# A change to a kernel

A Trainium2 kernel in raw Bass. Each change is traced through the code before it is run; then its result is given, and at the end why.

## The inputs

From the reference program:

~~~python
D_MODEL = 1024
BATCH = 1
SEQ = 512
DEPTH = 1
MEM_LEN = 256
CONV_WIDTH = D_MODEL // 2
CONV_K = 3
ATT_HEADS = 8
HEAD_DIM = 64
ATT_WIDTH = ATT_HEADS * HEAD_DIM
KV_GROUPS = 2
Q_PER_KV = ATT_HEADS // KV_GROUPS
KV_WIDTH = KV_GROUPS * HEAD_DIM
MIX_WIDTH = CONV_WIDTH + ATT_WIDTH
CMP_BLOCK = 32
CMP_STRIDE = 16
CMP_HIDDEN = 256
SLC_BLOCK = 64
N_SELECT = 16
WINDOW = 512
Q_BLOCK = 128
ROPE_THETA = 10000.0
X_HEADS = 4
X_HEAD_DIM = D_MODEL // X_HEADS
D_FF = -(-8 * D_MODEL // (3 * 256)) * 256
EPS = 1e-6
FORCE = 1e4
W_IN_COLS = 3 * CONV_WIDTH + ATT_WIDTH + 6 * KV_WIDTH + 3 * ATT_HEADS
GRID_W = 64
MEM_TOKENS = 256
MLSTM_HEADS = 4
MLSTM_QK_DIM = 64
MLSTM_V_DIM = 128
MLSTM_CHUNK = 64
MLSTM_CONV = 5
NA_HEADS = 8
NA_HEAD_DIM = 32
NA_WIN_ROWS = 8
NA_WIN_COLS = 16
MEM_HEADS = 4
MEM_HEAD_DIM = 64
N_BRANCH = 3
D_FF_2 = 4 * D_MODEL
MLSTM_QK_W = MLSTM_HEADS * MLSTM_QK_DIM
MLSTM_V_W = MLSTM_HEADS * MLSTM_V_DIM
NA_W = NA_HEADS * NA_HEAD_DIM
def setup_inputs(seed=0):
    out = dict(first_inputs(seed))
    for name, value in second_inputs(seed + 1).items():
        if name != "x":
            out[name + "_2"] = value
    return out
def setup_inputs(seed=0):
    import zlib
    import numpy as np
    out = dict(_drawn_inputs(seed))
    spreads = {}
    factors = {'pe_kc': 4.69,
     'conv_b_2': 8.0,
     'b_igate_2': 40.398,
     'g_mlstm_2': 3.849,
     'g_na_q_2': 8.0,
     'g_na_k_2': 8.0,
     'rpb_2': 48.682,
     'g_mem_2': 8.0,
     'g_mem_q_2': 8.0,
     'g_mem_k_2': 8.0}
    for name, (base, spread) in spreads.items():
        noise = np.random.default_rng([zlib.crc32(name.encode()), seed]).standard_normal(out[name].shape)
        drawn = base * np.exp(spread * noise) if base else spread * noise
        out[name] = __import__('jax').numpy.asarray(drawn.astype(out[name].dtype))
    for name, factor in factors.items():
        out[name] = (out[name] * factor).astype(out[name].dtype)
    return out
~~~

## The kernel

This version passes the check below. Parts that the changes do not touch are left out, as marked.

~~~python
from contextlib import ExitStack
import numpy as np
import concourse.bass as bass
from concourse import mybir
F32 = mybir.dt.float32
F32R = mybir.dt.float32r
I32 = mybir.dt.int32
ALU = mybir.AluOpType
ACT = mybir.ActivationFunctionType
X = mybir.AxisListType.X
P = 128
D, S, MEM = 1024, 512, 256
KT, ST, MT = D // P, S // P, MEM // P
# ... lines 14 to 36 left out
QUARTERS = tuple(slice(32 * i, 32 * i + 32) for i in range(4))
# ... lines 38 to 58 left out
class Plan:
# ... lines 60 to 66 left out
    def tile(self, g):
        n = len(self.tiles)
        bank = self.banks[self.turn % len(self.banks)]
        self.turn += 1
        before = self.bank_owner.get(bank)
# ... lines 72 to 75 left out
        self.tiles.append((bank, before, ranks))
        self.bank_owner[bank] = n
# ... lines 78 to 108 left out
def make_plan(a):
# ... lines 110 to 134 left out
    p.rows("vx", a["w_kv_x"], 1024, 2, 2, readers="X")
# ... lines 136 to 163 left out
    p.columns("gate2", w2, [2576 + b * D + cp * 256 for cp in range(4) for b in range(3)],
# ... lines 165 to 182 left out
        c.before = None
# ... lines 184 to 205 left out
def norm_tiles():
    out, base, scaled = [], 0, 0
    for phase, ntok, banks, kt0, gain in (
            ("x", ST, 2, 0, COL["norm_mix_pre"]), ("mem", MT, 2, 0, COL["norm_mem"]),
            ("att", ST, 1, 4, COL["norm_attn_out"]), ("hx", ST, 2, 0, COL["norm_x_pre"]),
            ("hf", ST, 2, 0, COL["norm_ffn_pre"]), ("mem2", MT, 2, 0, COL["g_mem_2"]),
# ... lines 212 to 219 left out
def program(nc, a, out):
# ... lines 221 to 230 left out
    with ExitStack() as ctx:
        def sb(name, shape, dt=F32):
            return ctx.enter_context(nc.sbuf_tensor(name, shape, dt))
        def sem(name):
            return ctx.enter_context(nc.semaphore(name))
        h = sb("h", [P, ST, D])
        xTh, xTl = sb("xT_high", [P, KT, S], F32R), sb("xT_low", [P, KT, S], F32R)
        raw = sb("raw", [P, RAW, CW])
        wh, wl = sb("w_high", [P, HL, CW], F32R), sb("w_low", [P, HL, CW], F32R)
        stage = sb("stage", [P, 2, D])
        qbuf = sb("qbuf", [P, 2, S])
        junk_at = nc.sbuf_base
        junk = sb("junk", [P, D], mybir.dt.bfloat16)
        mprob = nc.alloc_sbuf_tensor_at("mprob", [P, 2, MEM], F32, offset=junk_at)
        squares = nc.alloc_sbuf_tensor_at("squares", [P, S], F32, offset=junk_at)
        ident = sb("ident", [P, P])
        ones = sb("ones", [P, P])
        gcol = sb("gcol", [P, NCOL])
        rms = sb("rms", [P, 64])
        gates = sb("gates", [P, ST, 24])
        cmask = sb("cmask", [P, ST, NCMP])
        small = sb("small", [P, 96])
        shared = sb("share", [P, 512 + D])
        share, share2 = shared[:, 0:512], shared[:, 512:512 + D]
        eps_col = sb("eps_col", [P, 1])
        rpb_zero = sb("rpb_zero", [1, 64])
        acol = sb("acol", [P, 2, ST, 36])
        arena_bytes = 77888
        arena_at = nc.sbuf_base
        sb("arena", [P, arena_bytes // 4])
        def at(name, off, shape, dt=F32):
            size = 4
            for n in shape[1:]:
                size *= n
            assert off + size <= arena_bytes, name
            return nc.alloc_sbuf_tensor_at(name, shape, dt, offset=arena_at + off)
        zT = at("zT", 0, [P, 4, S + 2])
        bgT = at("bgT", 8256, [P, 4, S])
        memTh, memTl = at("memT_high", 0, [P, KT, MEM], F32R), at("memT_low", 8192, [P, KT, MEM], F32R)
        fk, fv = (at("blocks_k", 16448, [P, CMP // 2, GROUPS * NCMP]),
# ... lines 271 to 277 stand in the diff
        ynat = at("ynat", 32832, [P, ST, D])
        qxT = at("qxT", 32832, [P, KT, S])
        yatt = at("yatt", 53312, [P, ST, S])
        cdiag = nc.alloc_sbuf_tensor_at("conv_scale", [P, ST, P], F32, offset=junk_at)
        yconv = at("y_conv", 69696, [P, 4, S])
        qn = at("qn", 53312, [P, 2, S])
        qrot = at("qrot", 57408, [P, 2, S])
        mem_nat = at("mem_nat", 61504, [P, MT, D])
        xprob, xprobT = at("xprob", 53312, [P, 2, MEM]), at("xprobT", 55360, [P, MT, S])
        oxTh, oxTl = at("oxT_high", 0, [P, KT, S], F32R), at("oxT_low", 16448, [P, KT, S], F32R)
        silu = at("silu", 53312, [P, 2, S])
        o = 61504
        hidk = at("hidk", o, [P, 2, GROUPS * NCMP])
        hidv = at("hidv", o + 512, [P, 2, GROUPS, 4, 32])
        vbd = at("vbd", o + 2560, [P, GROUPS, 4, HD])
        scb = at("scb", o + 4608, [P, 8, NCMP])
        pc = at("pc", o + 5632, [P, 2, 8, 32])
        pcT = at("pcT", o + 7680, [P, 2, P])
        kcn, kcr = at("kcn", o + 8704, [32, P]), at("kcr", o + 9216, [32, P])
        kcT = at("kcT", o + 9728, [P, 32])
        cosT, sinT = at("cosT", o + 9856, [P, 5, HD]), at("sinT", o + 11136, [P, 5, HD])
        w2k, w2v = at("w2k", o + 12416, [P, 2, HD]), at("w2v", o + 12928, [P, 2, HD])
        peT = at("peT", o + 13440, [P, 2, CMP])
        posf = at("posf", o + 13696, [P, 5])
        posi = at("posi", o + 13728, [P, 5], I32)
        invf = at("invf", o + 13760, [P, 32])
        ang = at("ang", 24640, [P, 5, 32])
        angk = at("angk", 25280, [P, 5, 32])
        rows_in = at("rows_in", 25920, [NCOL, P])
        pe_in = at("pe_in", 26560, [CMP, 2, 2, HD])
        rtmp = at("rtmp", o, [P, 2, S])
        gnat = [at("gain_natural", 49216, [P, D]), shared[:, 0:D]]
# ... lines 310 to 316 left out
        qmT, kmT = at("qmT", 32832, [P, 2, S]), at("kmT", 36928, [P, 2, MEM])
        memkv = at("memkv", 38976, [P, MT, S])
# ... lines 319 to 321 left out
        mem_nat2 = at("mem_nat2", 61504, [P, MT, D])
        qkT = at("qkT", 55360, [P, 4, S])
        qkc = at("qkc", 63552, [P, 4, S + 4])
        mem2Th, mem2Tl = at("mem2T_high", 69696, [P, KT, MEM], F32R), at("mem2T_low", 61504, [P, KT, MEM], F32R)
        memkv_early = at("memkv_early", 57408, [P, MT, S])
# ... lines 327 to 330 left out
        inner_bias = [stage[:, hd // 4, 256 * (hd % 4):256 * (hd % 4) + 256] for hd in range(NH)]
# ... lines 332 to 334 left out
        hm_square = stage[:, 0, 0:S]
        nprob, nprobT = at("nprob", 63552, [P, 2, S]), at("nprobT", 67648, [P, 2, S])
        hmTh, hmTl = at("hmT_high", 0, [P, KT, S], F32R), at("hmT_low", 16448, [P, KT, S], F32R)
        yTh, yTl = at("yT_high", 32832, [P, KT, S], F32R), at("yT_low", 49216, [P, KT, S], F32R)
        sg2 = at("sg", 65600, [P, 2, 3, S])
        sg_third = stage[:, 1, :].rearrange("p (b s) -> p b s", b=2)
# ... lines 341 to 351 left out
        bank = [ctx.enter_context(nc.psum_tensor(f"bank{i}", [P, S], F32)) for i in range(8)]
        TB, SB = (bank[4], bank[5]), (bank[6], bank[7])
        QB = (bank[6], bank[7], bank[0], bank[1])
        hidT = [t[:, 0:2 * 64].rearrange("p (m j) -> p m j", m=2)[:, :, 0:GROUPS * NCMP] for t in SB]
        mscore, mturn = TB[1][:, 0:MEM], TB[1][:, MEM:2 * MEM]
        mout = [bank[2][:, 2 * (LV + 1):2 * (LV + 1) + P], bank[3][:, 2 * (LV + 1):2 * (LV + 1) + P]]
# ... lines 358 to 365 left out
        act_chain, dve_chain, pool_chain = sem("act_chain"), sem("dve_chain"), sem("pool_chain")
# ... lines 367 to 377 left out
        y_added, conv_inv, conv_bc = sem("y_added"), sem("conv_inverse"), sem("conv_scale_spread")
        qn_in, rot_ready, rot_tr, qkT_ready = sem("qn_in"), sem("rot_ready"), sem("rot_transposed"), sem("qkT_ready")
        rope_ang, rope_sin = sem("rope_angle"), sem("rope_sine")
        conv_y, conv_sq, conv_ss, conv_rms, conv_q, conv_hi, conv_lo = (
            sem("conv_y"), sem("conv_square"), sem("conv_sum"), sem("conv_rms"), sem("conv_q"),
# ... lines 383 to 388 left out
        s_done, s_taken, s_exp, pt_done, pt_a, pt_v, pv_done, o_taken = (
            sem("s_done"), sem("s_taken"), sem("s_exp"), sem("pt_done"), sem("pt_act"), sem("pt_dve"),
            sem("pv_done"), sem("o_taken"))
# ... lines 392 to 404 left out
            sem("l_mask"), sem("l_out"), sem("l_used"))
        b_masked, a_scores, a_taken, a_exp, a_tr, a_pta, a_ptv, a_out = (
            sem("b_masked"), sem("a_scores"), sem("a_taken"), sem("a_exp"), sem("a_tr"),
            sem("a_pt_act"), sem("a_pt_dve"), sem("a_out"))
        spill_out, gate_in, gate_ready = (
            [sem("spill_even"), sem("spill_odd")], [sem("gate_in_0"), sem("gate_in_1"), sem("gate_in_2")], sem("gate_ready"))
        m_scores, m_max, m_exp, m_norm, m_tr, m_pta, m_out, m_taken, m_hi, m_lo = (
            sem("m_scores"), sem("m_max"), sem("m_exp"), sem("m_norm"), sem("m_tr"), sem("m_pt_act"),
            sem("m_out"), sem("m_taken"), sem("m_hi"), sem("m_lo"))
        a_half = sem("a_half")
        gnat_in, y_sq = sem("gain_natural_in"), sem("y_squared")
        y_q, y_hi, y_lo, out_done = sem("y_q"), sem("y_hi"), sem("y_lo"), sem("out_done")
        block = ctx.enter_context(nc.Block())
        def evacuated(eng, n):
            for r, rank in plan.tiles[n][2].items():
                eng.wait_ge({"A": dense_a, "V": dense_v, "H": hid_q, "X": vx_taken}[r], rank)
        def tile_bank(n):
            return bank[plan.tiles[n][0]]
        def used(eng, c):
            if c.ends:
                eng.wait_ge(dense_done, c.tiles[-1][0] + 1)
            else:
                eng.wait_ge(chunk_used, c.rank)
        def group_used(eng, name):
            used(eng, G[name].chunks[-1])
        gate_tiles = [(c, k) for c in G["gate2"].chunks for k in range(2)]
        H_PIECES, T_PIECES = 4, 4
        LSTM_N = [(3, 3, 3, 3)] * 6 + [(3, 3, 3, 2)] * 2
        TAIL_N = (4, 3, 3)
        A_N = [2, 2, 2, 2, 2, 1, 2, 1, 2, 0, 0, 4, 4, 3, 3, 2]
        assert 6 * H_PIECES + sum(map(sum, LSTM_N)) + sum(TAIL_N) == 8 * 16 and sum(A_N) == 8 * 4
        assert 8 * 20 + 2 * ST * T_PIECES == 8 * len(gate_tiles)
# ... lines 437 to 450 stand in the diff
            return share2[:, S * (ph % 2):S * (ph % 2) + S]
        def branch_step(s):
            return (s - 6) // 4 if s >= 6 and s % 4 == 2 else None
        STEPS = 2 * ST * PER_GROUP + 2
        def head_pieces(it):
            return pieces("qx")[16 + 4 * it:20 + 4 * it]
        def tail_piece(i):
            return lstm_piece(2 * LH) + sum(TAIL_N[:i])
        def window_piece(s):
            return tail_piece(len(TAIL_N)) + sum(A_N[:s])
        def turn_piece(j):
            return window_piece(NH * ST // 2) + j * T_PIECES
        HEADS = (0, 1, 2, 3, 8, 9, 4, 5, 6, 7)
        def head_roots(i):
            return small[:, 16 + 16 * (i % 2):32 + 16 * (i % 2)]
        def mem_item(a):
            hd, qt = a // ST, a % ST
            return slice(MD * (hd % 2), MD * (hd % 2) + MD), hd, qt * P
        def window(s):
            return 4 * (s // (4 * ST)) + s % 4, (s // 4) % ST
        EDGE = ST - 1
        def item_keys(s):
            return P if window(s)[1] == EDGE else 2 * P
        def grid_tokens(t, qt):
            view = t.rearrange("p k (r c) -> p k c r", c=GW)
            ranges = [(0, 8, 0), (56, 64, 64)] if qt == EDGE else [(16 * (EDGE - 1 - qt) + 8, 16 * (EDGE - qt) + 8, 0)]
            return [(view[:, :, a:b, ::-1][:, :, ::-1, :], o, 8 * (b - a)) for a, b, o in ranges]
        def lstm_piece(it, si=0):
            return 6 * H_PIECES + sum(map(sum, LSTM_N[:it])) + (sum(LSTM_N[it][:si]) if si else 0)
        def bc(ap, shape):
            return ap.broadcast_to(shape)
        @block.sync
        def _(sp):
# ... lines 484 to 508 left out
            before = {
# ... lines 510 to 512 left out
                "vx": lambda: post_gain("norm_mix_post", o_taken, 2 * ST),
# ... lines 514 to 532 left out
            def natural_gain(i, name, dead, count):
                sp.wait_ge(dead, count)
                sp.dma_start(gnat[i][:, :], a[name].rearrange("(o d) -> o d", o=1).broadcast_to([P, D]))\
# ... lines 536 to 539 left out
            def post_gain(name, dead, count):
                sp.wait_ge(dead, count)
                sp.dma_start(gpost[:, :], a[name].rearrange("(o d) -> o d", o=1).broadcast_to([P, D]))\
# ... lines 543 to 580 left out
            for c in plan.chunks:
# ... lines 582 to 586 left out
                if c.group.name == "gate2":
                    i = c.group.chunks.index(c)
# ... lines 589 to 628 left out
        def _(pool):
# ... lines 630 to 636 left out
            own.link(pool.memset(ones[:, :], 1.0))
# ... lines 638 to 679 left out
            for s in range(STEPS):
# ... lines 681 to 683 left out
                if SUM_STEP + 2 <= s < SUM_STEP + 4:
                    for ct in range(2 * (s - SUM_STEP - 2), 2 * (s - SUM_STEP - 2) + 2):
                        pool.wait_ge(conv_hi, ct + 1)
                        own.tell(pool.tensor_tensor(xTl[:, ct, :], qbuf[:, ct % 2, :], xTh[:, ct, :].bitcast(F32),
                                                    ALU.subtract), conv_lo)
                ph = branch_step(s)
                if ph is not None:
                    qt = ATT_ORDER[ph // 2]
                    pool.wait_ge(o_taken, ph + 1)
# ... lines 693 to 717 left out
            for it in range(2 * LH):
                d = it // LH
                off = 0
                gate_low(lstm_piece(it), sum(LSTM_N[it]))
# ... lines 722 to 732 left out
            gate_low(tail_piece(0), sum(TAIL_N))
# ... lines 734 to 765 left out
        def span(d, si):
            return sum(LSPAN[d][:si]), LSPAN[d][si], si * P if d == 0 else 0
        @block.scalar
        def _(act):
# ... lines 770 to 786 left out
            def stat(key, src, width):
                i = STATS.index(key)
# ... lines 789 to 819 left out
            def evac(group, write, between=None):
                g = G[group]
                for c in g.chunks:
                    high(c.n + 1)
                    for n, first, last, m, ks in c.tiles:
                        if last and "A" in plan.tiles[n][2]:
                            act.wait_ge(dense_done, n + 1)
                            write(g.tiles.index(n), tile_bank(n))
# ... lines 828 to 835 left out
            stat(("x", 0), h[:, 0, :], D)
            high(0)
            stat(("x", 1), h[:, 1, :], D)
            hi(ntile["x", 0])
            stat(("x", 2), h[:, 2, :], D)
            high(1)
            hi(ntile["x", 1])
            stat(("x", 3), h[:, 3, :], D)
# ... lines 844 to 861 left out
            copy_out = {"bg": lambda t, src: act.copy(bgT[:, t, :], src[:, :]),
                        "cg": lambda t, src: act.copy(zT[:, t, 2:S + 2], src[:, :]),
                        "kx": lambda t, src: act.copy(kxT[:, t, :], src[:, 0:MEM]),
                        "qx": lambda t, src: act.mul(qxT[:, t, :], src[:, :], XD ** -0.5)}
            def pieces_out(ps):
                for c, k, q in ps:
                    if k == q == 0:
                        high(c.n + 1)
                    if q == 7 and c.group.name in copy_out:
                        n = c.tiles[k][0]
                        act.wait_ge(dense_done, n + 1)
                        own.tell(copy_out[c.group.name](c.group.tiles.index(n), tile_bank(n)), dense_a)
            def conv_square(ct):
                act.wait_ge(conv_y, ct + 1)
                own.tell(act.activation(stage[:, ct // 2, (ct % 2) * S:(ct % 2) * S + S], yconv[:, ct, :],
                                        ACT.Square), conv_sq)
            def conv_root():
                own.link(act.activation(rms[:, 63:64], eps_col[:, 0:1], ACT.Sqrt))
                act.wait_ge(conv_ss, 1)
                own.tell(act.activation(small[:, 40:44], bank[3][:, 0:ST], ACT.Sqrt, bias=eps_col[:, 0:1],
                                        scale=1.0 / 512), conv_rms)
                own.link(act.activation(rms[:, 63:64], eps_col[:, 0:1], ACT.Exp))
            def conv_high(first):
                group_used(act, "xin")
                for ct in (first, first + 1):
                    act.wait_ge(conv_q, ct + 1)
                    own.tell(act.copy(xTh[:, ct, :], qbuf[:, ct % 2, :]), conv_hi)
            for c in range(ST):
                act.wait_ge(c_shift, c + 1)
                if c >= 2:
                    act.wait_ge(c_tr, c - 1)
                own.tell(act.activation(pc[:, c % 2, :, 0:NCMP], scb[:, :, :], ACT.Exp, scale=HD ** -0.5), c_exp)
                pieces_out(cmp_pieces(c))
            def att_square(i):
                act.wait_ge(y_added, 2 * i + 2)
                k = STATS.index(("att", ATT_ORDER[i]))
                own.link(act.activation(junk[:, 0:S], yatt[:, ATT_ORDER[i], :], ACT.Square, accum_out=rms[:, k:k + 1]))
            for s in range(STEPS):
                if s < len(ITEMS):
                    qt, br, t = ITEMS[s]
                    n = (qt + 1) * P
                    den = 16 + 8 * (s // PER_GROUP % 2) + t
                    for g in range(GROUPS):
                        act.wait_ge(s_taken, 2 * s + g + 1)
                        own.tell(act.activation(prob[:, s % 2, g, 0:n], prob[:, s % 2, g, 0:n], ACT.Exp,
                                                bias=small[:, 4 * (s % 2) + g:4 * (s % 2) + g + 1],
                                                scale=-1.0,
                                                accum_out=small[:, den + PER_GROUP * g:den + PER_GROUP * g + 1]), s_exp)
                if 1 <= s <= len(ITEMS):
                    i = s - 1
                    k = ITEMS[i][0] + 1
                    act.wait_ge(pt_done, 2 * i + 1)
                    if i >= 2:
                        act.wait_ge(pv_done, i - 1)
# ... lines 916 to 923 stand in the diff
                    stat(("mem", 1), mem_nat[:, 1, :], D)
                if s == SUM_STEP:
                    conv_root()
                if SUM_STEP + 2 <= s < SUM_STEP + 4:
                    conv_high(2 * (s - SUM_STEP - 2))
                if MEM_STEP + 1 <= s < MEM_STEP + 3:
                    hi(ntile["mem", s - MEM_STEP - 1])
                if s in (20, 21, 29):
                    att_square((20, 21, 29).index(s))
                if s == len(ITEMS):
                    k = STATS.index(("att", ATT_ORDER[0]))
                    own.tell(act.activation(rms[:, k:k + 3], rms[:, k:k + 3], ACT.Sqrt, bias=eps_col[:, 0:1],
                                            scale=1.0 / 512), rms_done, 3)
            high(G["out"].chunks[1].n)
            act.wait_ge(o_taken, 2 * ST)
            stat(("att", ATT_ORDER[3]), yatt[:, ATT_ORDER[3], :], 512)
            for j in ATT_ORDER:
                hi(ntile["att", j])
            def post_halves(group, yname, hname, src_ready, following):
                g = G[group]
                summed = yname == "yf"
                def square(t, acc):
                    half, j = t // 4, t % 4
                    cs = slice(512 * half, 512 * half + 512)
                    n = g.tiles[t]
                    if summed:
                        evacuated(act, n)
                        src = ynat[:, j, cs]
                    else:
                        act.wait_ge(dense_done, n + 1)
                        src = tile_bank(n)[:, :]
                    own.tell(act.activation(junk[:, 0:512], src, ACT.Square, accum_out=acc), y_sq)
                for c in g.chunks[:2]:
                    high(c.n + 1)
                for j in range(ST):
                    square(j, rms[:, 56 + j:57 + j])
                    own.link(act.activation(rms[:, 56 + j:57 + j], rms[:, 56 + j:57 + j], ACT.Identity,
                                            bias=eps_col[:, 0:1], scale=1.0 / D))
                for c in g.chunks[2:]:
                    high(c.n + 1)
                for j in range(ST):
                    i = STATS.index((yname, j))
                    if j == ST - 1:
                        high(following.n + 1)
                    square(4 + j, rms[:, i:i + 1])
                    own.tell(act.activation(rms[:, i:i + 1], rms[:, i:i + 1], ACT.Sqrt, bias=rms[:, 56 + j:57 + j],
                                            scale=1.0 / D), rms_done)
# ... lines 971 to 974 left out
            def residual_stat(hname, j, src_ready):
                act.wait_ge(h_ready, src_ready + j + 1)
                stat((hname, j), h[:, j, :], D)
            def post(group, yname, hname, src_ready, filler=None):
                g = G[group]
                last = g.tiles[-4:]
                for c in g.chunks:
                    high(c.n + 1)
                    for n, first, lastc, j, ks in c.tiles:
                        if not lastc:
                            continue
                        half = g.tiles.index(n) // 4
# ... lines 987 to 989 left out
                        if half == 1:
                            if "V" in plan.tiles[n][2]:
                                evacuated(act, n)
                            stat((yname, j), ynat[:, j, :], D)
# ... lines 994 to 1002 left out
            def vx_out(j):
                g = G["vx"]
                high(g.chunks[j].n + 1)
                if j % 2:
                    for t in (j - 1, j):
                        n = g.tiles[t]
                        act.wait_ge(dense_done, n + 1)
                        own.tell(act.copy(vx[:, t % 2, 512 * (t // 2):512 * (t // 2) + 512], tile_bank(n)[:, :]),
# ... lines 1011 to 1013 left out
            def x_high(hd):
                for dt in range(2):
                    act.wait_ge(x_out, 2 * hd + dt + 1)
                    own.tell(act.copy(oxTh[:, 2 * hd + dt, :], bank[2 + dt][:, :]), x_hi)
# ... lines 1018 to 1022 left out
            for it in range(XH * ST):
# ... lines 1024 to 1026 left out
                own.tell(act.activation(xprob[:, it % 2, :], SB[it % 2][:, 0:MEM], ACT.Exp,
# ... lines 1028 to 1038 left out
            for s in range(3):
# ... lines 1040 to 1051 left out
                if s == 0:
                    act.wait_ge(mem2_in, 16)
                    stat(("mem2", 0), mem_nat2[:, 0, :], D)
                    stat(("mem2", 1), mem_nat2[:, 1, :], D)
# ... lines 1056 to 1074 left out
            own.tell(act.activation(gate_rows[:, 2, :], gate_rows[:, 2, :], ACT.Ln, bias=ones[0:36, 0:1]), gr_ln)
# ... lines 1076 to 1080 left out
            for ct in range(4):
                act.wait_ge(qk_conv, ct + 1)
                own.tell(act.activation(qkT[:, ct, :], qkT[:, ct, :], ACT.Silu), qk_ready)
            evac("o2", lambda t, src: own.tell(act.activation(og[:, t, :], src[:, :], ACT.Sigmoid), dense_a))
            def naqk_out(t, src):
                if t >= 2:
                    act.wait_ge(n_in, t - 1)
                own.tell(act.copy(stage[:, t % 2, 0:S], src[:, :]), dense_a)
# ... lines 1089 to 1132 left out
            def m_turned(a):
# ... lines 1134 to 1136 left out
                own.tell(act.copy(memkv[:, :, P * (a % 2):P * (a % 2) + P],
                                  mturn.rearrange("p (k q) -> p k q", k=MT)), m_pta)
            for it in range(2 * LH):
# ... lines 1140 to 1143 left out
                own.tell(act.copy(maxb[:, it % 2, :], bank[4][:, :]), l_bcin)
# ... lines 1145 to 1160 left out
            gate_high(tail_piece(0), sum(TAIL_N))
            gate_out(tail_piece(0), sum(TAIL_N))
# ... lines 1163 to 1229 left out
            for j in range(ST):
# ... lines 1231 to 1233 left out
                own.link(act.activation(rms[:, 56 + j:57 + j], rms[:, 56 + j:57 + j], ACT.Identity,
                                        bias=eps_col[:, 0:1], scale=1.0 / D))
            for j in range(ST):
                r = rms[:, STATS.index(("h4", j)):STATS.index(("h4", j)) + 1]
# ... lines 1238 to 1241 left out
                own.tell(act.activation(r, r, ACT.Sqrt, bias=rms[:, 56 + j:57 + j], scale=1.0 / D), rms_done)
# ... lines 1243 to 1261 left out
        def _(dve):
            own = Own(dve, dve_chain)
            def xn(phase, j, width):
                i = ntile[phase, j]
                k = STATS.index((phase, j))
# ... lines 1267 to 1270 left out
                if phase in NATURAL:
                    dve.wait_ge(gnat_in, 16 * (NATURAL.index(phase) + 1))
                    own.tell(dve.scalar_tensor_tensor(out=stage[:, i % 2, :], in0=h[:, j, :], scalar=rms[:, k:k + 1],
# ... lines 1274 to 1276 left out
                dst = mem_nat[:, j, :] if phase == "mem" else stage[:, i % 2, 0:width]
# ... lines 1278 to 1287 left out
            def ql(phase, j):
                i = ntile[phase, j]
                first, gain = NT[i][3], NT[i][5]
                for b in range(NT[i][2]):
# ... lines 1292 to 1294 left out
                    src = (bank if phase == "mem" else TB)[r % 2][:, 0:n * P].rearrange("p (k t) -> p k t", k=n)
# ... lines 1296 to 1320 left out
            norm("x", ST, D)
# ... lines 1322 to 1420 left out
            def conv(ct):
                src = tile_in("xin", ct)
                evacuated(dve, G["cg"].tiles[ct])
                own.tell(dve.tensor_tensor(zT[:, ct, 2:S + 2], zT[:, ct, 2:S + 2], src[:, :], ALU.mult), dense_v)
                w = lambda k: gcol[:, COL["conv_w"] + 4 * k + ct:COL["conv_w"] + 4 * k + ct + 1]
                own.link(dve.tensor_scalar(qbuf[:, 0, :], zT[:, ct, 0:S], w(0), None, ALU.mult))
                for k in (1, 2):
                    own.link(dve.scalar_tensor_tensor(out=qbuf[:, 0, :], in0=zT[:, ct, k:S + k], scalar=w(k),
                                                      in1=qbuf[:, 0, :], op0=ALU.mult, op1=ALU.add))
                evacuated(dve, G["bg"].tiles[ct])
                own.tell(dve.tensor_tensor(yconv[:, ct, :], qbuf[:, 0, :], bgT[:, ct, :], ALU.mult), conv_y)
# ... lines 1432 to 1436 left out
            def conv_scaled(first):
                dve.wait_ge(conv_bc, 1)
                for ct in (first, first + 1):
                    if ct >= 2:
                        dve.wait_ge(conv_lo, ct - 1)
                    g = gcol[:, COL["norm_conv_out"] + ct:COL["norm_conv_out"] + ct + 1]
                    own.tell(dve.scalar_tensor_tensor(out=qbuf[:, ct % 2, :], in0=yconv[:, ct, :], scalar=g,
                                                      in1=bank[3][:, :], op0=ALU.mult, op1=ALU.mult), conv_q)
            for c in range(ST):
# ... lines 1446 to 1459 left out
                if c == 0:
                    own.link(dve.tensor_scalar(small[:, 32:40], small[:, 32:40], small[:, 95:96], None, ALU.mult))
                dve.wait_ge(c_tr, c + 1)
                if c:
                    dve.wait_ge(c_out, c)
                own.tell(dve.tensor_copy(pcT[:, :, :], TB[0][:, 0:2 * P].rearrange("p (g q) -> p g q", g=2)), c_trin)
                dve.wait_ge(c_out, c + 1)
                own.tell(dve.tensor_tensor(yatt[:, c, :].rearrange("p (h d) -> p h d", h=8),
                                           bank[3][:, :].rearrange("p (h d) -> p h d", h=8),
                                           bc(small[:, 32:40, None], [P, 8, HD]), ALU.mult), c_used)
            def branch_out(ph):
                qt, br = ATT_ORDER[ph // 2], ph % 2
                dve.wait_ge(s_exp, 8 * ph + 8)
                den, scale = small[:, 16 + 8 * (ph % 2):24 + 8 * (ph % 2)], small[:, 32:40]
                own.link(dve.reciprocal(scale, den))
                own.link(dve.tensor_tensor(scale, scale, gates[:, qt, 1 + br:24:3], ALU.mult))
                dve.wait_ge(pv_done, 4 * ph + 4)
                if ph >= 2:
                    dve.wait_ge(y_added, ph - 1)
                v = lambda z: z.rearrange("p (h d) -> p h d", h=8)
                return dve.tensor_tensor(v(branch(ph)), v(bank[2 + br][:, :]), bc(scale[:, :, None], [P, 8, HD]), ALU.mult)
            for s in range(STEPS):
                if s < len(ITEMS):
                    qt = ITEMS[s][0]
                    n = (qt + 1) * P
                    if s >= 2:
                        dve.wait_ge(pt_done, 2 * s - 2)
                    dve.wait_ge(s_done, 2 * s + 2)
                    for g in range(GROUPS):
                        o = 4 * (s % 2) + g
                        own.tell(dve.tensor_tensor_reduce(
# ... lines 1491 to 1498 stand in the diff
                    i = s - 1
                    k = ITEMS[i][0] + 1
                    dve.wait_ge(pt_done, 2 * i + 2)
                    if i >= 2:
                        dve.wait_ge(pv_done, i - 1)
                    own.tell(dve.tensor_copy(probT[:, i % 2, 1, 0:k, :],
                                             TB[1][:, 0:k * P].rearrange("p (k q) -> p k q", k=k)), pt_v)
                if branch_step(s) is not None:
                    own.tell(branch_out(branch_step(s)), o_taken)
                if s == STAT_STEP + 1:
                    xn("mem", 0, D)
                    xn("mem", 1, D)
                if s == SUM_STEP + 1:
                    conv_inverse()
                if MEM_STEP + 1 <= s < MEM_STEP + 3:
                    ql("mem", s - MEM_STEP - 1)
            first, second, third, last = ATT_ORDER
            xn("att", first, 512)
            own.link(branch_out(2 * ST - 1))
            dve.wait_ge(y_added, 2 * ST - 1)
            own.tell(dve.tensor_tensor(yatt[:, last, :], yatt[:, last, :], branch(2 * ST - 1), ALU.add), o_taken)
            xn("att", second, 512)
            ql("att", first)
            xn("att", third, 512)
            ql("att", second)
            xn("att", last, 512)
            ql("att", third)
            ql("att", last)
            def post(yname, j, gains):
                k = STATS.index((yname, j))
                dve.wait_ge(rms_done, k + 1)
# ... lines 1530 to 1534 left out
            def staggered(name, j):
                if j:
                    xn(name, j - 1, D)
                if j >= 2:
                    ql(name, j - 2)
                if j == 3:
                    xn(name, 3, D)
# ... lines 1542 to 1546 left out
            def attention(scores, mx, exp_, normed, tr, pts, outs, prob_, probT_, items, final):
                for it in range(items):
# ... lines 1549 to 1552 left out
                    own.tell(dve.tensor_reduce(small[:, c:c + 1], SB[c][:, 0:MEM], X, ALU.max, negate=True), mx)
# ... lines 1554 to 1569 left out
            def x_low(hd):
                for dt in range(2):
                    dve.wait_ge(x_hi, 2 * hd + dt + 1)
                    own.tell(dve.tensor_tensor(oxTl[:, 2 * hd + dt, :], bank[2 + dt][:, :],
# ... lines 1574 to 1576 left out
            def post_halves(group, yname, hname, gains, squared):
# ... lines 1578 to 1599 left out
                for j in range(ST):
                    k = STATS.index((yname, j))
# ... lines 1602 to 1609 left out
                    xn(hname, j, D)
# ... lines 1611 to 1618 left out
            for s in range(3):
# ... lines 1620 to 1627 left out
                if s == 0:
                    xn("mem2", 0, D)
                    xn("mem2", 1, D)
# ... lines 1631 to 1649 left out
            for ct in range(4):
                w = lambda k: gcol[:, COL["conv_w_2"] + 4 * k + ct:COL["conv_w_2"] + 4 * k + ct + 1]
                cb = gcol[:, COL["conv_b_2"] + ct:COL["conv_b_2"] + ct + 1]
                evacuated(dve, G["qk2"].tiles[ct])
                own.link(dve.tensor_scalar(qkT[:, ct, :], qkc[:, ct, 0:S], w(0), cb, ALU.mult, ALU.add))
                for k in range(1, 5):
                    ins = dve.scalar_tensor_tensor(out=qkT[:, ct, :], in0=qkc[:, ct, k:S + k], scalar=w(k),
                                                   in1=qkT[:, ct, :], op0=ALU.mult, op1=ALU.add)
# ... lines 1658 to 1662 left out
            for ps, step in ((fw, 1), (bw, -1)):
                own.link(dve.tensor_tensor_scan(R[ps, 3, ::step], bc(ones[ps, 0:1], [4, S]), R[ps, 1, ::step], 0.0,
# ... lines 1665 to 1675 left out
            def head_source(i):
                t = HEADS[i]
                if t < 4:
                    return stage[:, t % 2, 0:S], 16, ND, na_gain, 8
# ... lines 1680 to 1695 left out
            def head_norm(i):
                src, heads, d, gain, scaled = head_source(i)
                v = lambda z: z.rearrange("p (h d) -> p h d", h=heads)
                dst = stage[:, i % 2, S:S + heads * d]
# ... lines 1700 to 1740 left out
            def l_result(it):
                d, hd = it // LH, it % LH
                lo = bank[2], bank[3]
# ... lines 1744 to 1806 left out
            for g in range(NH * ST // 2 + 1):
# ... lines 1808 to 1826 left out
                if g == 10:
                    dve.wait_ge(a_out, 8)
                    own.tell(dve.tensor_copy(hraw, bank[2][:, :]), a_half)
# ... lines 1830 to 1845 left out
            for half, o in enumerate((hraw, bank[3][:, :])):
# ... lines 1847 to 1871 left out
            for cp in range(4):
                for m in range(2):
                    dve.wait_ge(gate_ready, 2 * cp + m + 1)
                    gate = [g[:, k, :] for g, b0, b1 in sg(2 * cp + m) for k in range(b1 - b0)]
                    for b in range(3):
                        src = tile_in(f"proj2_{cp}", 3 * m + b)
                        dst = qbuf[:, m, :] if b == 0 else stage[:, 0, (b - 1) * S:b * S]
                        own.tell(dve.tensor_tensor(dst, gate[b], src[:, :], ALU.mult), dense_v)
                    own.link(dve.tensor_tensor(qbuf[:, m, :], qbuf[:, m, :], stage[:, 0, 0:S], ALU.add))
                    own.tell(dve.tensor_tensor(qbuf[:, m, :], qbuf[:, m, :], stage[:, 0, S:2 * S], ALU.add), y_q)
# ... lines 1882 to 1891 left out
            for j in range(ST):
# ... lines 1893 to 1895 left out
                xn("h4", j, D)
# ... lines 1897 to 1907 left out
        def _(pe):
# ... lines 1909 to 1912 left out
            def turn(phase, j):
                i = ntile[phase, j]
                pe.wait_ge(xn_ready, i + 1)
                for b in range(NT[i][2]):
# ... lines 1917 to 1925 left out
                    src = mem_nat[:, j, 512 * b:512 * b + 512] if phase == "mem" else \
                        hna[:, j, :] if phase == "hna" else hsum[:, j, :] if phase == "hm" else \
                        stage[:, i % 2, 512 * b:512 * b + 512]
                    transpose_blocks((bank if phase == "mem" else TB)[r % 2], src, 2 if phase == "hna" else 4).then_inc(tr_done, 1)
# ... lines 1930 to 2027 left out
            def x_pieces(ps):
                for c, k, q in ps:
                    if c.group.name == "kx":
                        product(c, k, memTh, memTl, MEM, piece=q)
# ... lines 2032 to 2039 left out
            def low_all(phase):
                turned_ready(phase, ST if phase not in ("mem", "mem2") else MT)
# ... lines 2042 to 2111 left out
            for c in range(ST):
                if c:
                    pe.wait_ge(c_shift, c)
                for t in range(PER_GROUP):
                    for g in range(GROUPS):
                        ps = slice(HD * g, HD * g + HD)
                        o = t * NCMP
                        mm = pe.matmul(SB[g][:, o:o + NCMP], qT[ps, t, c * P:(c + 1) * P], kcT[ps, 0:NCMP],
                                       start=True, stop=True)
                        if t == PER_GROUP - 1:
                            mm.then_inc(c_scores, 1)
                x_pieces(cmp_pieces(c))
                pe.wait_ge(c_exp, c + 1)
                if c:
                    pe.wait_ge(c_trin, c)
                for g in range(GROUPS):
                    mm = pe.transpose(TB[0][:, g * P:(g + 1) * P],
                                      pc[:, c % 2, 4 * g:4 * g + 4, :].rearrange("p h j -> p (h j)"), ident[:, :])
                mm.then_inc(c_tr, 1)
                pe.wait_ge(c_trin, c + 1)
                if c:
                    pe.wait_ge(c_used, c)
                for g in range(GROUPS):
                    mm = pe.matmul(bank[3][:, g * 256:(g + 1) * 256], pcT[:, g, :],
                                   vbd[:, g, :, :].rearrange("p r d -> p (r d)"), start=True, stop=True)
                mm.then_inc(c_out, 1)
            pe.wait_ge(c_used, ST)
            for s in range(STEPS):
                if s < len(ITEMS):
                    qt, br, t = ITEMS[s]
                    n = (qt + 1) * P
                    if s:
                        pe.wait_ge(s_taken, 2 * s)
                    for g in range(GROUPS):
# ... lines 2146 to 2151 stand in the diff
                if 1 <= s <= len(ITEMS):
                    i = s - 1
                    k = ITEMS[i][0] + 1
                    for g, evac_sem in ((0, pt_a), (1, pt_v)):
                        pe.wait_ge(s_exp, 2 * i + g + 1)
                        if i:
                            pe.wait_ge(evac_sem, i)
                        transpose_blocks(TB[g], prob[:, i % 2, g, :], k).then_inc(pt_done, 1)
                if s >= 2:
                    i = s - 2
                    qt, br, t = ITEMS[i]
                    pe.wait_ge(pt_a, i + 1)
                    pe.wait_ge(pt_v, i + 1)
# ... lines 2165 to 2171 stand in the diff
                        for k in range(qt + 1):
                            for qs in HALVES:
                                mm = pe.matmul(bank[2 + br][qs, o:o + HD], probT[:, i % 2, g, k, qs],
# ... lines 2175 to 2190 stand in the diff
                if MEM_STEP <= s < MEM_STEP + 2:
                    turn("mem", s - MEM_STEP)
            pe.wait_ge(conv_lo, 4)
            for i, c in enumerate(G["out"].chunks):
                if i == 1:
                    low_all("att")
                for k in range(ST):
                    if i == 0 and k >= 2:
                        pe.wait_ge(o_taken, 2 * ST - 3 + k)
                    product(c, k, xTh, xTl)
                    if i == 0:
                        turn("att", ATT_ORDER[k])
            for i, c in enumerate(G["vx"].chunks):
                for k in range(2):
                    product(c, k, memTh, memTl)
                if i:
                    turn("hx", i - 1)
            turn("hx", 3)
            low_all("hx")
            x_pieces(pieces("qx")[0:16])
            evacuated(pe, G["out"].tiles[-1])
            evacuated(pe, G["vx"].tiles[-1])
            for it in range(XH * ST + 2):
                if it < XH * ST:
                    hd, qt = it // ST, it % ST
                    if qt == 0:
                        evacuated(pe, G["qx"].tiles[2 * hd + 1])
                    if it >= 2:
                        pe.wait_ge(x_exp, it - 1)
                    for k in range(2):
                        mm = pe.matmul(SB[it % 2][:, 0:MEM], qxT[:, 2 * hd + k, qt * P:(qt + 1) * P],
                                       kxT[:, 2 * hd + k, :], start=k == 0, stop=k == 1)
# ... lines 2223 to 2238 left out
                if it % 4 == 1 and it > 1:
# ... lines 2240 to 2242 left out
                    for dt in range(2):
                        if hd:
                            pe.wait_ge(x_lo, 2 * (hd - 1) + dt + 1)
                        for k in range(2):
                            o = hd * XD + dt * P
                            mm = pe.matmul(bank[2 + dt][:, :], vx[:, k, o:o + P], xprobT[:, k, :],
# ... lines 2249 to 2254 left out
            for s in range(3):
# ... lines 2256 to 2264 left out
                if s == 0:
                    for j in range(MT):
# ... lines 2267 to 2278 left out
            def turn_heads(i):
# ... lines 2280 to 2284 left out
                transpose_blocks(TB[i % 2], stage[:, i % 2, S:2 * S], 4 if i < 4 else 2).then_inc(n_tr, 1)
# ... lines 2286 to 2309 left out
            def mem_turn(a):
                pe.wait_ge(m_norm, a + 1)
                transpose_blocks(mturn, mprob[:, a % 2, :], MT).then_inc(m_tr, 1)
            def mem_values(i):
# ... lines 2314 to 2316 left out
                for j in range(2):
                    ps, hd, q0 = mem_item(2 * i + j)
                    for k in range(MT):
                        mm = pe.matmul(mout[j][ps, :], memkv[:, k, 256 + hd * MD:256 + hd * MD + MD],
                                       memkv[:, k, P * j:P * j + P], start=k == 0, stop=k == MT - 1)
# ... lines 2322 to 2324 left out
            for it in range(2 * LH + 1):
# ... lines 2326 to 2356 left out
                if it:
# ... lines 2358 to 2361 left out
                    pair = bank[2], bank[3]
# ... lines 2363 to 2395 left out
            def window_values(s, weights):
                hd, qt = window(s)
                vs = slice(hd * ND, (hd + 1) * ND)
                to = bank[2 + s // 16][:, (s % 16) * ND:(s % 16 + 1) * ND]
# ... lines 2400 to 2403 left out
                for k in range(2):
                    for qs in HALVES:
                        mm = pe.matmul(to[qs, :], weights[:, P * k + qs.start:P * k + qs.stop], navq[:, i + k, vs],
# ... lines 2407 to 2464 left out
def kernel(**inputs):
# ... lines 2466 to 2475 left out
    out = nc.dram_tensor("out_0", (1, S, D), F32, kind="ExternalOutput").ap()
# ... lines 2477 to 2479 left out
~~~

## The check

Each version is built for the chip and then run in the instruction-level simulator with its race detector on. The run must end, and the outputs must be finite and agree with the reference within bounds. A version can fail by a data race, a semaphore race, a deadlock, NaN or inf, wrong values, a read of memory that it has not written, or a refusal by the build. The simulator fills memory that was never written with NaN and refuses most reads of bytes that still belong to an earlier tile. The race detector takes semaphore waits and drains, with what follows from them, as order. Queue order serves between TensorE's matmuls and transposes, except in the row-tile case below; on another engine it does not order a compute instruction's write after an earlier compute instruction's read, whatever the distance. It also counts as data races, when nothing orders them, two engines on one PSUM bank and 32-partition quadrant, reads included; two matmuls from different row tiles of one tiling mode into one bank and quadrant; and two Pool instructions in which different Q7 cores both read or both write the same 16 partitions, the cores being counted from each operand's start partition. A wait on an engine's compute instruction covers its earlier compute instructions. Most reads of SBUF or PSUM bytes last written under another tensor's name are refused, padding included.

## Change 1, to the kernel above

~~~diff
--- before.py
+++ after.py
@@ -271,7 +271,7 @@
                   at("blocks_v", 20448, [P, CMP // 2, GROUPS * NCMP]))
         prob = at("prob", 16448, [P, 2, 2, S])
         probT = at("probT", 24640, [P, 2, 2, ST, P])
-        kxT, vx = at("kxT", 69696, [P, KT, MEM]), at("vx", 61504, [P, MT, D])
+        kxT, vx = at("kxT", 61504, [P, KT, MEM]), at("vx", 69696, [P, MT, D])
         qT = at("qT", 32832, [P, PER_GROUP, S])
         kT = at("kT", 41024, [P, 2, S])
         kvn = at("kvn", 45120, [P, ST, S])
@@ -437,14 +437,19 @@
         def pieces(*names):
             return [(c, k, q) for name in names for c in G[name].chunks for k in range(2) for q in range(8)]
         early, middle, late = pieces("bg"), pieces("cg", "xin"), pieces("kx")
-        STAT_STEP, CONV_STEP, MEM_STEP, SUM_STEP, KX_STEP = 3, 5, 9, 10, 13
-        KX_N = [3] * 20 + [4]
+        STAT_STEP, MEM_STEP, KX_STEP, SUM_STEP = 3, 13, 17, 19
+        MID_N = [6] * 8 + [4] * 4
+        CONV_STEPS = (7, 8, 10, 12)
+        KX_N = [4] * 13 + [3] * 4
+        assert sum(MID_N) == len(middle) and len(MID_N) <= KX_STEP
+        assert all(sum(MID_N[:CONV_STEPS[ct]]) >= 32 + 8 * ct + 8 for ct in range(4))
         assert sum(KX_N) == len(late) and KX_STEP + len(KX_N) == 2 * ST * PER_GROUP + 2
         def cmp_pieces(c):
             return early[8 * c:8 * c + 8]
         def item_pieces(s):
             if s < KX_STEP:
-                return middle[8 * s:8 * s + 8]
+                o = sum(MID_N[:s])
+                return middle[o:o + sum(MID_N[s:s + 1])]
             o = sum(KX_N[:s - KX_STEP])
             return late[o:o + KX_N[s - KX_STEP]]
         def branch(ph):
@@ -916,8 +921,8 @@
                     own.tell(act.copy(probT[:, i % 2, 0, 0:k, :],
                                       TB[0][:, 0:k * P].rearrange("p (k q) -> p k q", k=k)), pt_a)
                 pieces_out(item_pieces(s))
-                if CONV_STEP + 1 <= s < CONV_STEP + 5:
-                    conv_square(s - CONV_STEP - 1)
+                if s - 1 in CONV_STEPS:
+                    conv_square(CONV_STEPS.index(s - 1))
                 if s == STAT_STEP:
                     act.wait_ge(mem_in, 16)
                     stat(("mem", 0), mem_nat[:, 0, :], D)
@@ -1491,8 +1496,8 @@
                             out=prob[:, s % 2, g, 0:n], in0=SB[g][:, 0:n], in1=causal[:, 512 - n:512],
                             scale=-HD ** -0.5, scalar=3e38, op0=ALU.add, op1=ALU.min, accum_out=small[:, o:o + 1]),
                             s_taken)
-                if CONV_STEP <= s < CONV_STEP + 4:
-                    conv(s - CONV_STEP)
+                if s in CONV_STEPS:
+                    conv(CONV_STEPS.index(s))
                 if SUM_STEP + 2 <= s < SUM_STEP + 4:
                     conv_scaled(2 * (s - SUM_STEP - 2))
                 if 1 <= s <= len(ITEMS):
@@ -2146,6 +2151,16 @@
                         ps = slice(HD * g, HD * g + HD)
                         pe.matmul(SB[g][:, 0:n], qT[ps, t, qt * P:(qt + 1) * P], kT[ps, br, 0:n],
                                   start=True, stop=True).then_inc(s_done, 1)
+                if s == SUM_STEP:
+                    pe.wait_ge(conv_sq, 4)
+                    pe.wait_ge(o_taken, 4)
+                    for j in range(ST):
+                        for ct in range(4):
+                            for qs in QUARTERS:
+                                o = (ct % 2) * S + j * P + qs.start
+                                mm = pe.matmul(bank[3][qs, j:j + 1], stage[:, ct // 2, o:o + 32], ones[:, 0:1],
+                                               start=ct == 0, stop=ct == 3)
+                    mm.then_inc(conv_ss, 1)
                 if s == KX_STEP:
                     low_all("mem")
                 x_pieces(item_pieces(s))
@@ -2165,7 +2180,7 @@
                     ph = i // PER_GROUP
                     if i % PER_GROUP == 0 and ph >= 2:
                         pe.wait_ge(o_taken, ph - 1)
-                        if s == SUM_STEP + 4:
+                        if s == SUM_STEP + 3:
                             pe.wait_ge(conv_q, 4)
                     for g in range(GROUPS):
                         o = (PER_GROUP * g + t) * HD
@@ -2175,16 +2190,6 @@
                                                kvn[:, k, 256 * br + P + HD * g:256 * br + P + HD * g + HD],
                                                start=k == 0, stop=k == qt)
                     mm.then_inc(pv_done, 1)
-                if s == SUM_STEP:
-                    pe.wait_ge(conv_sq, 4)
-                    pe.wait_ge(o_taken, 2)
-                    for j in range(ST):
-                        for ct in range(4):
-                            for qs in QUARTERS:
-                                o = (ct % 2) * S + j * P + qs.start
-                                mm = pe.matmul(bank[3][qs, j:j + 1], stage[:, ct // 2, o:o + 32], ones[:, 0:1],
-                                               start=ct == 0, stop=ct == 3)
-                    mm.then_inc(conv_ss, 1)
                 if s == SUM_STEP + 1:
                     pe.wait_ge(conv_inv, 1)
                     pe.matmul(bank[3][:, :], ones[:, :], cdiag[:, :, :], start=True, stop=True).then_inc(conv_bc, 1)
~~~

### Trace

1. The diff, hunk by hunk.
 - Layout: `kxT` moves to arena 61504 and `vx` to 69696; both are 8192 bytes.
 - Schedule: `MEM_STEP` 9→13, `KX_STEP` 13→17, `SUM_STEP` 10→19. `MID_N` and a new `KX_N` set pieces per step, `CONV_STEPS` the steps of `conv`.
 - ACT: `conv_square` follows `CONV_STEPS` by one step.
 - DVE: `conv` runs at 7, 8, 10, 12.
 - PE: the column-sum block moves ahead of `x_pieces` and waits `o_taken` 4 instead of 2.
 - PE: the `conv_q` wait moves to `SUM_STEP + 3`.
 - PE: the old sum block is removed.
 - Moved without an edited line: `conv_root`, `conv_inverse`, `conv_scaled`, `conv_high`, Pool's `conv_lo` and the broadcast matmul all follow `SUM_STEP`; the mem `turn`, `hi` and `ql` follow `MEM_STEP`.

2. Counts. `middle` is cg plus xin, four tiles each, 64 pieces; `MID_N` gives 48 + 16 = 64. `KX_N` gives 52 + 12 = 64, and 17 + 17 = 34 steps. At the conv steps the prefix sums are 42, 48, 56, 64 against 40, 48, 56, 64. For steps 12 to 16 `sum(MID_N[s:s + 1])` is 0, so the slice is empty. All asserts hold.

3. Are `kxT`'s new bytes free? 61504 to 69696 held `mem_nat`, read by PE in `turn("mem", …)` at steps 13 and 14. The first kx tile needs eight pieces, four each at steps 17 and 18, so `act.copy(kxT[:, t, :], …)` comes at step 18 after `act.wait_ge(dense_done, n + 1)`. That PE increment follows the transposes on the same queue. DVE's in-place write of `mem_nat` reached PE through `xn_ready`. This place is ordered.

4. Are `vx`'s new bytes free? They hold `yconv`, last read by DVE in `conv_scaled` at steps 21 and 22. PE waits `pe.wait_ge(conv_lo, 4)` before the out chunks, and `conv_lo` follows `conv_hi`, which follows `conv_q`. The vx evacuation waits on later PE products. The overwrite is therefore ordered. `mem_nat2` at 61504 now replaces `kxT`; its DMA wait is left out. The printed bytes it formerly shared with `vx` died with the value matmuls, which are issued after the scores reading `kxT`.

5. Mem transposes against xin tiles: if they share a bank, is `conv(3)` at DVE step 12 finished before PE step 13's `turn`? `s_taken` 26 is met before `conv(3)`. PE step 13 also waits `evac_sem` at i = 12, meaning `pt_v` 12, and that copy stands after `conv` in DVE step 12. It closes on `pe.wait_ge(evac_sem, i)`.

6. PSUM bank 3. `branch_step` gives phases 0, 1, 2, 3, 4 at steps 6, 10, 14, 18, 22. Phase 3 has `br` 1, reading `bank[3]`, and raises `o_taken` to 4 at DVE step 18. PE step 19 waits for 4 before its sums, while PV of phase 4 (steps 18 to 21) writes bank 2. Phase 5 starts at i = 20, s = 22 = `SUM_STEP + 3`, where PE waits `conv_q` 4. The next bank 3 writer is therefore held behind `conv_scaled`'s last read.

7. Could these waits deadlock?
 - PE step 19 needs `conv_sq` 4 from ACT step 13 and `o_taken` 4 from DVE step 18, which needs `pv_done` 16 from PE step 17.
 - ACT step 19 `conv_root` needs `conv_ss` from PE step 19.
 - DVE step 20 `conv_inverse` follows, and PE waits `conv_inv` at the end of step 20.
 - DVE step 22 needs `conv_lo` 1 and 2 from Pool step 21, which needs ACT step 21.
 - PE step 22 then sees `conv_q` 4.
 No cycle appears.

8. What else lives where the moved blocks work? The broadcast operand is `cdiag`, allocated at `offset=junk_at`: [P, 4, 128] fp32, 2048 bytes. `junk` is [P, 1024] bf16, the same 2048 bytes. So any ACT instruction that dumps its main output into `junk` overwrites `cdiag`. Within the item loop these are the stats at step 3 and `att_square` at steps 20, 21 and 29.

9. Does `att_square` now fall into the life of `cdiag`? The body of `conv_inverse` is left out, but the PE side is printed: at s = `SUM_STEP + 1` = 20, `pe.wait_ge(conv_inv, 1)` and then `pe.matmul(bank[3][:, :], ones[:, :], cdiag[:, :, :], …)`. At ACT step 20, `att_square(0)` issues `act.activation(junk[:, 0:S], yatt[…], ACT.Square, …)`, writing bytes 0 to 1023 of the same region. Formerly the matmul stood at step 11, nine steps earlier.

10. Is there an order between the two at step 20? ACT waits, in program order:
 - `s_taken` 41 and 42, set by DVE's score reductions at the head of its step 20.
 - `pt_done` 39, set by PE's transpose of item 19 during PE step 20.
 - `pv_done` 18, from PE step 19.
 - `dense_done` for the kx tile. `late[12:16]` holds k = 1, q = 4 to 7, issued by PE before that transpose.
 - `y_added` 2 inside `att_square`, given by Pool after phase 1 around step 10.

 The cdiag matmul is the last printed item of PE step 20, after PV. None of these waits can reflect it, nor DVE's `conv_inv` just ahead of it.

11. Could the order run the other way, ACT's write first? PE's matmul follows `conv_inv`, for which `conv_inverse` consumes the root of ACT step 19. PE step 20's printed waits on ACT are `s_exp` 39 and 40, and `pt_a` 19 for both the transpose and PV. All are raised before `att_square(0)` on ACT's queue. That function ends in `own.link`, with no printed signal to PE or DVE. So ACT's write is unordered with PE's read on the printed lines. The hidden DVE write of `cdiag` would have the same trouble.

12. Step 21: `conv_high(0)` precedes `att_square(1)` and waits `conv_q`, which follows `conv_bc` and hence the matmul. That one is ordered, so only `att_square(0)` at step 20 is exposed.

13. Weighing. The counts, arena swap, bank 3 handover and wait chain hold. The fault is the `junk`/`cdiag` alias: ACT's square at step 20 and PE's broadcast read at step 20 touch the same SBUF bytes with no semaphore path either way. The race detector should meet this on every schedule. Corrupted scale factors, or a refusal of bytes last written under `junk`, would need a particular timing. A data race is the forecast.

Verdict before the run: it fails with a data race (chance of passing: 5 in 100).

### Result

The version failed with a data race.

~~~text
RaceCondition: Single-core race (core 0)
WRITE(junk) without proper synchronization with prior op WRITE(conv_scale_67) which is DVE instruction #291, but this WRITE is only synchronized with DVE instructions through #288.
Prior Instruction I-5189 : DVE TensorTensor wait:S[dve_chain]>=105 out=[dt.float32@conv_scale_67_set:[[512, 128], [1, 512]]] in=[dt.float32@ident_set:[[128, 128], [0, 4], [1, 128]], dt.float32@small_set+40:[[96, 128], [1, 4], [0, 128]]] op=AluOpType.mult  update:S[conv_inverse]++1
Current Instruction I-2227 : ACT Activation wait:S[y_added]>=2 out=[dt.bfloat16@junk_set:[[1024, 128], [1, 512]], dt.float32@rms_set+6:[[64, 128], [1, 1]]] in=[dt.float32@yatt_66_set:[[2048, 128], [1, 512]], 0, 1, 0] func=ActivationFunctionType.Square  update:S[act_chain]++1
  F
~~~

## Trying a fix

Step 11 found it: the message's ACT write of `junk`, with `y_added` 2 and `rms` column 6, is `att_square(0)`. DVE #291 writes `conv_scale` and raises `conv_inverse`; ACT is ordered only through #288. Moving the squares to steps 21 and 22, behind `conv_high`, supplies `conv_q`.

~~~diff
--- before.py
+++ after.py
@@ -934,6 +934,6 @@
                 if MEM_STEP + 1 <= s < MEM_STEP + 3:
                     hi(ntile["mem", s - MEM_STEP - 1])
-                if s in (20, 21, 29):
-                    att_square((20, 21, 29).index(s))
+                if s in (21, 22, 29):
+                    att_square((21, 22, 29).index(s))
                 if s == len(ITEMS):
                     k = STATS.index(("att", ATT_ORDER[0]))
~~~

At step 21 `conv_high(0)` waits for `conv_q`, which follows DVE's wait for `conv_bc` and so both the write and the matmul read of `cdiag`. `att_square(0)` then writes `junk` in order. The counts of `y_added` 2 and 4 are already met by phases 1 and 3, and the root at step 32 stays later. The remaining risk is a second race in left-out lines, such as the `mem_nat2` load over the moved `kxT`. Chance of passing: 84 in 100.

The patched version passed the check.

The pass confirms that `att_square(0)` at step 21 stands in order behind the `cdiag` write and read; the patched version was not run on a chip. It cures the fault and keeps the new schedule, giving up only the first two squares' places one step earlier. The second square was already ordered at step 21; its move keeps the tuple's steps distinct. The run showed no race at the `mem_nat2` load.

## Why change 1 failed

The rule is the check's: engines are ordered by semaphore waits and what follows from them, and two names at one offset are the same bytes. Before the change, `conv_inverse` and the matmul that reads `cdiag` stood at step 11, so the `s_taken` and `pt_done` counts that ACT waits for at step 20 covered both.

A chip would be exposed too: the Trainium skill's architecture page calls unsynchronized concurrent access a real hazard, and the square could overwrite scale factors before PE reads them (not run).

The trace in hindsight. Steps 8 to 11 decided it: the alias, then the waits of ACT step 20. Those steps hold. The trace followed mainly PE's read of `cdiag`; the message names the DVE write of it, which step 10 ("nor DVE's `conv_inv` just ahead of it") and step 11 also found unordered. That DVE write rested on the left-out body of `conv_inverse`, and the message now shows it. Step 12's claim that `conv_high(0)` orders a later square is the path the patched version uses. The `mem_nat2` DMA wait left open in step 4 is settled for the simulator by that pass, as the patched version keeps the layout.

To carry over. When a change moves a block to another step, list the other names whose bytes overlap its scratch buffers, and check that each access under those names is ordered, directly or through other waits, either before the block's first write or after its last access.
